# A change to a kernel

A Trainium2 kernel in Tile. Each change is traced through the code before it is run; then its result is given, and at the end why.

## The inputs

From the reference program:

~~~python
D_MODEL = 1024
BATCH = 1
SEQ = 2048
DEPTH = 1
DEC_BATCH = 8
DEC_SEQ = 16
PAST_LEN = 2048
CHUNK = 64
S5_GROUP = 16
S5_GROUPS = 32
S5_WIDTH = S5_GROUP * S5_GROUPS
S5_STATE = 64
LRU_WIDTH = D_MODEL
LRU_HEADS = 16
LRU_HEAD_DIM = LRU_WIDTH // LRU_HEADS
LRU_C = 8.0
CONV_W = 4
IN_COLS = 2 * S5_WIDTH + 2 * LRU_WIDTH + 2 * D_MODEL
EPS = 1e-6
DT_MIN = 1e-3
DT_MAX = 1e-1
kernel_name = 'hybrid_s5_rglru_stream_step'
~~~

The reference program's inputs, by name, type and shape:

~~~text
x_prompt: float32 [1, 2048, 1024]
x_sample: float32 [8, 16, 1024]
state_s5: float32 [1, 8, 32, 64, 2]
state_lru: float32 [1, 8, 1024]
state_conv: float32 [1, 8, 3, 1024]
ln_gain: float32 [1, 1024]
w_in: float32 [1, 1024, 5120]
s5_lambda_re: float32 [1, 32, 64]
s5_lambda_im: float32 [1, 32, 64]
s5_log_dt: float32 [1, 32]
s5_b_re: float32 [1, 32, 64, 16]
s5_b_im: float32 [1, 32, 64, 16]
s5_c_re: float32 [1, 32, 16, 64]
s5_c_im: float32 [1, 32, 16, 64]
s5_d: float32 [1, 32, 16]
w_glu: float32 [1, 512, 512]
b_glu: float32 [1, 512]
conv_w: float32 [1, 4, 1024]
conv_b: float32 [1, 1024]
lru_wa: float32 [1, 16, 64, 64]
lru_ba: float32 [1, 16, 64]
lru_wx: float32 [1, 16, 64, 64]
lru_bx: float32 [1, 16, 64]
lru_lambda: float32 [1, 1024]
w_pa: float32 [1, 512, 1024]
w_pb: float32 [1, 1024, 1024]
w_out: float32 [1, 1024, 1024]
final_gain: float32 [1024]
~~~

## The kernel

This version passes the check below. Parts that the changes do not touch are left out, as marked.

~~~python
import math
from contextlib import ExitStack
import numpy as np
import concourse.bass as bass
from concourse import mybir
F32 = mybir.dt.float32
F16 = mybir.dt.float16
I32 = mybir.dt.int32
AF = mybir.ActivationFunctionType
ALU = mybir.AluOpType
MUL, ADD, SUB, MAX, MIN = ALU.mult, ALU.add, ALU.subtract, ALU.max, ALU.min
PSUM = bass.MemoryType.PSUM
DRAM = bass.MemoryType.DRAM
P = 128
D = 1024
KB = D // P
SEQ = 2048
NS, SS = 8, 16
# ... lines 19 to 25 stand in the diff
C_UA, C_ZA, C_UB, C_ZB, C_GA, C_GB = 0, 512, 1024, 2048, 3072, 4096
WS = 2.0 ** 8
YS = 2.0 ** 4
LS = 2.0 ** -5
US = 2.0 ** 6
WBS = 2.0 ** 12
VS = 2.0 ** 8
WCS = 2.0 ** 8
# ... lines 34 to 36 left out
def build(tc, I, O):
    nc = tc.nc
    V, S, G, PE, SP = nc.vector, nc.scalar, nc.gpsimd, nc.tensor, nc.sync
    def tt(out, a, b, op):
        V.tensor_tensor(out=out, in0=a, in1=b, op=op)
    def stt(out, a, s, b, op0, op1):
        V.scalar_tensor_tensor(out=out, in0=a, scalar=s, in1=b, op0=op0, op1=op1)
    def ts(out, a, s1, s2=None, op0=MUL, op1=None):
        if op1 is None:
            V.tensor_scalar(out=out, in0=a, scalar1=s1, scalar2=None, op0=op0)
        else:
            V.tensor_scalar(out=out, in0=a, scalar1=s1, scalar2=s2, op0=op0, op1=op1)
    def act(out, a, f, **kw):
# ... lines 50 to 57 stand in the diff
        cp = es.enter_context(tc.tile_pool(name="cp", bufs=1))
        wp = es.enter_context(tc.tile_pool(name="wp", bufs=1))
        def ps(tag, shape=(P, 512)):
            bufs = {"mm": 4, "a": 2, "b": 2}[tag]
            return psp.tile(list(shape), F32, tag=tag, name="ps_" + tag, bufs=bufs)
# ... lines 63 to 67 left out
        SP.dma_start(out=ident, in_=I["c_ident"])
        sgn = cp.tile([P, 1], F32, name="sgn")
        hpi = cp.tile([P, 1], F32, name="hpi")
        V.memset(hpi, math.pi / 2)
# ... lines 72 to 78 left out
        uD = dr.tile([512 * 8, 544], F16, name="uD")
        parD = dr.tile([16, P, NPAR], F32, name="parD")
        kpD = dr.tile([16, 2, 16, 2, 384], F16, name="kpD")
# ... lines 82 to 84 left out
        w_in = I["w_in"][0]
        def wcol(ap, c, nk):
            return ap[:, c:c + P].rearrange("(k p) c -> p k c", p=P)[:, 0:nk]
        def wsplit(dst, raw, nk):
            scopy(dst[:, 0:nk, 0], raw[:, 0:nk], WS)
            stt(dst[:, 0:nk, 1], raw[:, 0:nk], WS, dst[:, 0:nk, 0], MUL, SUB)
        class Stream:
            def __init__(self, jobs):
                self.jobs, self.raw, self.sp, self.nl, self.ns = jobs, {}, {}, 0, 0
            def load(self):
                if self.nl < len(self.jobs):
                    src, nk = self.jobs[self.nl]
                    r = wp.tile([P, KB, P], F32, tag="wraw", name="wraw", bufs=2)
                    SP.dma_start(out=r[:, 0:nk], in_=src)
                    self.raw[self.nl] = r
                    self.nl += 1
            def split(self):
                if self.ns < len(self.jobs):
                    w = wp.tile([P, KB, 2, P], F16, tag="wsp", name="wsp", bufs=3)
# ... lines 104 to 116 stand in the diff
            V.reciprocal(out=r, in_=r)
            ts(ss, ss, 1.0 / D, EPS, MUL, ADD)
            tt(t, r, r, MUL)
            tt(t, t, ss, MUL)
            ts(t, t, -0.5, 1.5, MUL, ADD)
            tt(r, r, t, MUL)
        hT = []
        def gemm(p, W, rhs, nk):
            for k in range(nk):
                xh, xl = rhs(k)
                PE.matmul(p, lhsT=W[:, k, 0], rhs=xh, start=(k == 0), stop=False)
                PE.matmul(p, lhsT=W[:, k, 0], rhs=xl, start=False, stop=False)
                PE.matmul(p, lhsT=W[:, k, 1], rhs=xh, start=False, stop=(k == nk - 1))
        def proj(W, n, tag="mm"):
            w = TILES[n][1]
            p = ps(tag)[:, :w]
            gemm(p, W, lambda k: (hT[n][:, k, 0], hT[n][:, k, 1]), KB)
            return p
        def transp(out, in_):
            k = in_.shape[0]
            PE.matmul(out, lhsT=in_, rhs=ident[0:k, 0:k], start=True, stop=True, is_transpose=True)
        hctx = ExitStack()
        hp = hctx.enter_context(tc.tile_pool(name="hp", bufs=1))
        for n, (t0, w) in enumerate(TILES):
            hT.append(hp.tile([P, KB, 2, w], F16, name=f"hT{n}"))
        jobs = []
        for b in range(8):
            jobs.append((wcol(w_in, C_UB + P * b, KB), KB))
            jobs.append((wcol(w_in, C_ZB + P * b, KB), KB))
        for m in range(8):
            jobs.append((wcol(w_in, C_GB + P * m, KB), KB))
            jobs.append((wcol(I["w_pb"][0], P * m, KB), KB))
        for j in [("z", 0), ("z", 1), ("g", 0), ("z", 2), ("g", 1), ("z", 3), ("g", 2), ("g", 3)]:
            if j[0] == "z":
                jobs.append((wcol(w_in, C_ZA + P * j[1], KB), KB))
            else:
                jobs.append((wcol(I["w_glu"][0], P * j[1], 4), 4))
        pa_order = [("g", 0), ("p", 0), ("g", 1), ("p", 1), ("g", 2), ("p", 2), ("g", 3), ("p", 3),
                    ("g", 4), ("p", 4), ("g", 5), ("g", 6), ("g", 7), ("p", 5), ("p", 6), ("p", 7)]
        for j in pa_order:
            if j[0] == "g":
                jobs.append((wcol(w_in, C_GA + P * j[1], KB), KB))
            else:
                jobs.append((wcol(I["w_pa"][0], P * j[1], 4), 4))
        ws = Stream(jobs)
        x_p, x_s = I["x_prompt"][0], I["x_sample"].rearrange("b t d -> (b t) d")
        def xrows(t0):
            return x_p[t0:t0 + P] if t0 < SEQ else x_s[t0 - SEQ:t0 - SEQ + P]
        with ExitStack() as p1x:
            p1 = p1x.enter_context(tc.tile_pool(name="p1", bufs=1))
            xts = {}
            def load_x(n):
                t0, w = TILES[n]
                for i in range(w // P):
                    xt = p1.tile([P, D], F32, tag="xt", name="xt", bufs=4)
                    SP.dma_start(out=xt, in_=xrows(t0 + P * i))
                    xts[n, i] = xt
            rowg = p1.tile([8, P], F32, name="rowg")
            SP.dma_start(out=rowg, in_=I["ln_gain"][0].rearrange("(b c) -> b c", c=P))
# ... lines 176 to 178 left out
            for m in range(2):
                r = wp.tile([P, KB, P], F32, tag="wraw", name="wraw", bufs=2)
                SP.dma_start(out=r, in_=wcol(w_in, C_UA + P * m, KB))
                wraws.append(r)
            SP.dma_start(out=sgn, in_=I["c_sgn"])
            rows = p1.tile([68, P], F32, name="rows")
            for r0, r1, src in ((32, 40, I["conv_b"][0]), (56, 64, I["lru_lambda"][0]), (64, 68, I["b_glu"][0])):
                SP.dma_start(out=rows[r0:r1], in_=src.rearrange("(b c) -> b c", c=P))
            SP.dma_start(out=rows[0:32], in_=I["conv_w"][0].rearrange("k (b c) -> (k b) c", c=P))
            SP.dma_start(out=rows[40:48], in_=I["lru_ba"][0].rearrange("(b h) c -> b (h c)", h=2))
            SP.dma_start(out=rows[48:56], in_=I["lru_bx"][0].rearrange("(b h) c -> b (h c)", h=2))
# ... lines 190 to 214 stand in the diff
                    pt = ps("ab"[k % 2])[:, :w]
                    for i in range(w // P):
                        transp(pt[:, P * i:P * i + P], xts[n, i][:, P * k:P * k + P])
                    act(hT[n][:, k, 0], pt, AF.Copy, scale=ln_c[:, k:k + 1])
                    stt(hT[n][:, k, 1], pt, ln_c[:, k:k + 1], hT[n][:, k, 0], MUL, SUB)
            uE = [p1.tile([P, 8, 2, 2, NC], F16, name=f"uE{m}") for m in range(4)]
            def evac_ua(m, n, p):
                t0, w = TILES[n]
                c0, c1 = t0 // Q, (t0 + w) // Q
                pv = p.rearrange("p (c j t) -> p j t c", j=2, t=8)
                for j in range(2):
                    scopy(uE[m][:, :, 0, j, c0:c1], pv[:, j], US / WS)
                for j in range(2):
                    stt(uE[m][:, :, 1, j, c0:c1], pv[:, j], US / WS, uE[m][:, :, 0, j, c0:c1], MUL, SUB)
            def params():
                pp = ps("a")
                transp(pp[:, 0:68], rows)
                V.tensor_copy(out=PC[:, 8:76], in_=pp[:, 0:68])
                ts(HB, PC[:, 48:68], 0.5)
                ts(HB[:, 16:20], bg_c, 0.5)
                sp_t = p1.tile([P, 6, 8], F32, name="sp_t")
# ... lines 236 to 241 stand in the diff
                tt(z2, zz, zz, MUL)
                V.memset(acc, 1.0 / 19)
                for k in range(8, -1, -1):
                    tt(acc, acc, z2, MUL)
                    ts(acc, acc, 1.0 / (2 * k + 1), op0=ADD)
                tt(acc, acc, zz, MUL)
                ts(t8, lam_c, -1.0, 0.0, MUL, MAX)
                stt(acc, acc, 2.0, t8, MUL, ADD)
# ... lines 250 to 259 stand in the diff
                ld = p1.tile([48, 2], F32, name="ld")
                SP.dma_start(out=ld[32:48], in_=I["s5_log_dt"][0].rearrange("(q g) -> q g", g=2))
                V.tensor_copy(out=R3[32:48].rearrange("q (g p) -> q g p", g=2),
                              in_=ld[32:48, :, None].to_broadcast([16, 2, 64]))
                bst = p1.tile([P, 32, 16], F32, name="bst")
                bsw = p1.tile([P, 32, 16], F32, name="bsw")
                bre, bim = (I[k][0].rearrange("g p h -> p g h") for k in ("s5_b_re", "s5_b_im"))
                SP.dma_start(out=bst[0:64], in_=bre)
                SP.dma_start(out=bst[64:128], in_=bim)
                SP.dma_start(out=bsw[0:64], in_=bim)
                SP.dma_start(out=bsw[64:128], in_=bre)
                cn = p1.tile([P, 2, 4, 2, 64], F32, name="cn")
                cre, cim = (I[k][0].rearrange("(a g) h p -> (g h) a p", a=4) for k in ("s5_c_re", "s5_c_im"))
                SP.dma_start(out=cn[:, 0, :, 0], in_=cre)
                SP.dma_start(out=cn[:, 0, :, 1], in_=cim)
                SP.dma_start(out=cn[:, 1, :, 0], in_=cim)
                SP.dma_start(out=cn[:, 1, :, 1], in_=cre)
                yield
                pp = ps("a")
                transp(pp[:, 0:48], R3)
                SQ = p1.tile([P, 48, 16], F32, name="SQ")
                free = list(range(48))
                def nt(k=1):
# ... lines 283 to 285 left out
                pr3 = nt(3)
# ... lines 287 to 289 left out
                def pexp(out, x):
                    n, r, a = nt(), nt(), nt()
                    ts(x, x, -87.0, 88.0, MAX, MIN)
                    ts(n, x, 1.0 / math.log(2.0), MAGIC, MUL, ADD)
                    ts(n, n, -MAGIC, op0=ADD)
                    stt(r, n, -0.693359375, x, MUL, ADD)
                    stt(r, n, 2.12194440e-4, r, MUL, ADD)
                    V.memset(a, 1.0 / 5040)
                    for f in (720, 120, 24, 6, 2, 1, 1):
                        tt(a, a, r, MUL)
                        ts(a, a, 1.0 / f, op0=ADD)
                    ts(n, n, 127.0, 8388608.0, ADD, MUL)
                    V.tensor_copy(out=r.bitcast(I32), in_=n)
                    tt(out, a, r, MUL)
                dt_ = nt()
                tmp = nt()
# ... lines 306 to 311 stand in the diff
                yield
                ang2 = nt(2)
                kq = nt(2)
                tt(ang2[:, 0], lim, dt_, MUL)
                def reduce_(a, k):
                    ts(k, a, 0.5 / math.pi, MAGIC, MUL, ADD)
                    ts(k, k, -MAGIC, op0=ADD)
                    for c in (6.28125, 1.93405151367e-3, 1.25566021e-6):
                        stt(a, k, -c, a, MUL, ADD)
                reduce_(ang2[:, 0], kq[:, 0])
                ts(ang2[:, 1], ang2[:, 0], 16.0)
                reduce_(ang2[:, 1], kq[:, 1])
                ts(ang2, ang2, 3.1415925, -3.1415925, MIN, MAX)
                sn, cs = nt(2), nt(2)
# ... lines 326 to 331 stand in the diff
                tt(lr, mag, cs[:, 0], MUL)
                tt(li, mag, sn[:, 0], MUL)
                den, nr, t1_, t2_ = nt(), nt(), nt(), nt()
                tt(t1_, lre, lre, MUL)
# ... lines 336 to 338 left out
                ts(nr, lr, -1.0, op0=ADD)
# ... lines 340 to 345 left out
                tt(ci, t1_, t2_, SUB)
                tt(ci, ci, den, MUL)
                yield
                m16 = nt()
# ... lines 350 to 354 left out
                stk = p1.tile([P, 4, 16, 2], F32, name="stk")
# ... lines 356 to 359 left out
                pw = p1.tile([P, 2, 32, 17], F32, name="pw")
                V.memset(pw[:, 0, :, 0:1], 1.0)
                V.memset(pw[:, 1, :, 0:1], 0.0)
                e2 = p1.tile([P, 2, 16, 64], F32, name="e2")
                ef = e2.rearrange("p r q c -> p (r q c)")
                pwt = ef[:, 0:512].rearrange("p (r g e) -> p r g e", r=2, g=32)
                V.tensor_copy(out=pw[:, :, :, 1], in_=stk[:, 0:2])
                def cmul(o_r, o_i, ar, ai, br, bi, t1, t2):
                    tt(t1, ar, br, MUL)
                    tt(t2, ai, bi, MUL)
                    tt(o_r, t1, t2, SUB)
                    tt(t1, ar, bi, MUL)
                    tt(t2, ai, br, MUL)
                    tt(o_i, t1, t2, ADD)
                yield
                k = 1
                while k < 16:
                    br, bi = (pw[:, r, :, k:k + 1].to_broadcast([P, 32, k]) for r in range(2))
                    cmul(pw[:, 0, :, k + 1:2 * k + 1], pw[:, 1, :, k + 1:2 * k + 1],
                         pw[:, 0, :, 1:k + 1], pw[:, 1, :, 1:k + 1], br, bi, pwt[:, 0, :, 0:k], pwt[:, 1, :, 0:k])
                    k *= 2
                    yield
                yield
                ts(bsw[0:64], bsw[0:64], -1.0)
# ... lines 384 to 390 left out
                tt(bsw, bt[:, 2], bt[:, 3], SUB)
                yield
                cc = p1.tile([P, 2, 512], F32, name="cc")
                for i in range(2):
                    pp = ps("a")
                    for a in range(4):
                        transp(pp[:, P * a:P * a + P], cn[:, i, a].rearrange("p r x -> p (r x)"))
                    ts(cc[:, i], pp, sgn if i == 0 else -1.0)
                yield
                et = p1.tile([P, 2, 16, P], F32, name="et")
                un = nt(2)
                t1_ = nt()
# ... lines 403 to 405 left out
                ts(t1_, t1_, -0.5, 1.5, MUL, ADD)
                V.memset(et[:, 0, :, 0:1], 1.0)
                V.memset(et[:, 1, :, 0:1], 0.0)
                tt(et[:, 0, :, 1], cs[:, 1], t1_, MUL)
                tt(et[:, 1, :, 1], sn[:, 1], t1_, MUL)
                k = 1
# ... lines 412 to 419 stand in the diff
                pv = parD.rearrange("q p x -> p q x")
                G.dma_start(out=pv[:, :, O_PR:O_PR + 34], in_=pw[:, 0].rearrange("p (q g) e -> p q (g e)", g=2))
                G.dma_start(out=pv[:, :, O_PI:O_PI + 34], in_=pw[:, 1].rearrange("p (q g) e -> p q (g e)", g=2))
                for o, src in ((O_B, bst), (O_BS, bsw)):
                    G.dma_start(out=pv[:, :, o:o + 32], in_=src.rearrange("p (q g) h -> p q (g h)", g=2))
                for o, src in ((O_C, cc[:, 0]), (O_CS, cc[:, 1])):
                    G.dma_start(out=pv[:, :, o:o + 32], in_=src.rearrange("p (q x) -> p q x", x=32))
                G.dma_start(out=pv[:, :, O_ER:O_ER + P], in_=et[:, 0])
                G.dma_start(out=pv[:, :, O_EI:O_EI + P], in_=et[:, 1])
                m16c = p1.tile([P, 16], F32, name="m16c")
                V.tensor_copy(out=m16c, in_=m16)
                G.dma_start(out=pv[:, :, O_M], in_=m16c)
            prep = params()
            def split_ua(m):
                w = p1.tile([P, KB, 2, P], F16, name=f"wua{m}")
                wsplit(w, wraws[m], KB)
                wua.append(w)
                if m < 2:
# ... lines 438 to 467 stand in the diff
            for _ in prep:
                pass
        gctx = ExitStack()
        gp = gctx.enter_context(tc.tile_pool(name="gp", bufs=1, side="right", reuse_waits="tile"))
        NSMALL = 17
        slots = 51
        def gt(shape, dt=F32, name="g"):
            return gp.tile(list(shape), dt, tag="g", name=name, bufs=slots)
        def wt(n, dt=F32, name="g", extra=()):
            w = TILES[n][1]
            if n == NT - 1:
                return gp.tile([P] + list(extra) + [w], dt, tag="s", name=name, bufs=NSMALL)
            return gt([P] + list(extra) + [w], dt, name)
# ... lines 481 to 486 left out
        SP.dma_start(out=rows2, in_=I["state_lru"][0].rearrange("s (b c) -> (s b) c", c=P))
        rows3 = [gt([96, P], F32, name=f"rows3{i}") for i in range(2)]
        cst = I["state_conv"][0].rearrange("s k (b c) -> (s k b) c", c=P)
        for i in range(2):
            SP.dma_start(out=rows3[i], in_=cst[96 * i:96 * i + 96])
        def lru_states():
            pp = ps("b")
# ... lines 494 to 496 left out
            ts(lrs[:, 0:64], pp[:, 0:64], LS)
# ... lines 498 to 503 left out
        def load_bd(b):
            r = wbd[b % 2]
            for i, k in enumerate(("lru_wa", "lru_wx")):
                for h in range(2):
                    SP.dma_start(out=r[64 * h:64 * h + 64, i, 64 * h:64 * h + 64], in_=I[k][0, 2 * b + h])
        def split_bd(b):
            w = gt([P, 2, 2, P], F16, name="wbs")
# ... lines 511 to 515 left out
        st = {}
        def conv_tile(b, n, p):
            t0, w = TILES[n]
            cw = [PC[:, 8 + 8 * k + b:9 + 8 * k + b] for k in range(4)]
            cb = PC[:, 40 + b:41 + b]
            xc = wt(n, name="xc")
            if n < NT - 1:
                ub = gt([P, 3 + w], name="ub")
                if n == 0:
                    V.memset(ub[:, 0:3], 0.0)
                else:
                    V.tensor_copy(out=ub[:, 0:3], in_=st["ub"][:, w:w + 3])
                scopy(ub[:, 3:], p, 1.0 / WS)
                st["ub"] = ub
                if n == NT - 2:
                    V.tensor_copy(out=CT[:, 0, :, b], in_=ub[:, w:w + 3])
                src = [ub[:, k:k + w] for k in range(4)]
                xo = xc
            else:
                ub = gt([P, NS, 3 + SS], name="ub")
                V.tensor_copy(out=ub[:, :, 0:3], in_=CS[:, :, :, b])
                scopy(ub[:, :, 3:], p.rearrange("p (s t) -> p s t", s=NS), 1.0 / WS)
                V.tensor_copy(out=CT[:, 1:, :, b], in_=ub[:, :, SS:SS + 3])
                src = [ub[:, :, k:k + SS] for k in range(4)]
                xo = xc.rearrange("p (s t) -> p s t", s=NS)
# ... lines 541 to 550 stand in the diff
            out = []
            for i, tag in enumerate("ab"):
                p = ps(tag)[:, :w]
# ... lines 554 to 566 stand in the diff
            stt(q, a, 1.0, q, ADD, MUL)
            st[b, n] = (a, pt, q)
        def root_tile(b, n):
            pt = st[b, n][1]
            act(pt, pt, AF.Sqrt, scale=(0.5 * LS) ** 2)
        def scan_tile(b, n):
            a, pt, q = st[b, n]
            if n < NT - 1:
                w = TILES[n][1]
                tt(q, q, pt, MUL)
                prev = st.get(("h", b, n - 1))
                V.tensor_tensor_scan(out=q, data0=a, data1=q, initial=0.0 if n == 0 else prev[:, w - 1:w],
                                     op0=MUL, op1=ADD)
                if n == NT - 2:
                    ts(LL[:, 0, b:b + 1], q[:, w - 1:w], 1.0 / LS)
                st["h", b, n] = q
            else:
                ax, gx = gt([P, NS, SS + 1], name="ax"), gt([P, NS, SS + 1], name="gx")
                V.memset(ax[:, :, 0:1], 0.0)
                scopy(ax[:, :, 1:], a.rearrange("p (s t) -> p s t", s=NS))
                V.tensor_copy(out=gx[:, :, 0], in_=H0[:, :, b])
                tt(gx[:, :, 1:], q.rearrange("p (s t) -> p s t", s=NS), pt.rearrange("p (s t) -> p s t", s=NS), MUL)
# ... lines 589 to 591 left out
                ts(LL[:, 1:, b], gx[:, :, SS], 1.0 / LS)
                st["h", b, n] = gx
        def silu_tile(b, n, p):
            sz = wt(n, name="sz")
            act(sz, p, AF.Tanh, scale=0.5 / WS)
            stt(sz, sz, 1.0, p, ADD, MUL)
            st["z", b, n] = sz
        def y_tile(b, n):
            h, sz = st.pop(("h", b, n)), st.pop(("z", b, n))
            if n < NT - 1:
# ... lines 602 to 604 left out
                tt(szv, h[:, :, 1:], szv, MUL)
            y = wt(n, F16, "y", (2,))
            scopy(y[:, 0], sz)
            tt(y[:, 1], sz, y[:, 0], SUB)
            Y[b, n] = y
# ... lines 610 to 642 stand in the diff
        h0n, dn, e16 = sm[:, 0:256], sm[0:16, 256:320], sm[0:64, 320:336]
        dT = sm[0:64, 336:352]
        kadd = gt([64, 16, 16], name="kadd")
        V.memset(dn, 0.0)
        s5d = I["s5_d"][0].rearrange("(q g) h -> q g h", g=2)
        SP.dma_start(out=dn[:, 0:16], in_=s5d[:, 0])
        SP.dma_start(out=dn[:, 48:64], in_=s5d[:, 1])
        SP.dma_start(out=h0n, in_=I["state_s5"][0].rearrange("s (q g) p r -> (s q) (g p r)", g=2))
        SP.dma_start(out=e16, in_=I["c_e16"])
        def s5_init(_):
            pp = ps("b")
# ... lines 654 to 657 left out
            ts(h0s, pp[:, 0:256].rearrange("p (r s q) -> p r q s", r=2, s=NS), VS)
# ... lines 659 to 661 left out
        def s5_load(q):
            par = gt([P, NPAR], name="par")
            SP.dma_start(out=par, in_=parD[q])
            u = gt([P, 2, 2, 2, NC], F16, name="u")
            SP.dma_start(out=u.rearrange("p g l j c -> p g (l j c)"),
                     in_=uD[256 * q:256 * q + 256].rearrange("(g p) x -> p g x", g=2))
            sv[q] = {"par": par, "u": u}
        def s5_mats(q):
# ... lines 670 to 676 left out
            for nm, pr_, pi_, m1, m2 in (("wb", O_PR, O_PI, O_B, O_BS), ("wc", O_PR, O_PI, O_C, O_CS)):
                w_, t = gt([P, 2, 2, 16, 8], name=nm), gt([P, 2, 2, 16, 8], name="t")
                for dst, po, mo in ((w_, pr_, m1), (t, pi_, m2)):
# ... lines 680 to 734 left out
        def s5_pe2(q):
# ... lines 736 to 742 left out
            for g in range(2):
                for r in range(2):
                    src, dst = p[64 * r:64 * r + 64, g], v[64 * g:64 * g + 64, r]
# ... lines 746 to 769 left out
            for g in range(2):
                for r in range(2):
                    dst, src = hst[64 * r:64 * r + 64, g], hh[64 * g:64 * g + 64, :, r]
# ... lines 773 to 777 left out
        def s5_pe3(q):
# ... lines 779 to 781 left out
            for g in range(2):
# ... lines 783 to 794 left out
                sc = 1.0 / (VS * WCS)
# ... lines 796 to 816 left out
        def out_states():
# ... lines 818 to 828 left out
            G.dma_start(out=O["lru_s"][0].rearrange("s (b c) -> (s b) c", c=P), in_=so[8:72, 0])
            cpv = O["conv_p"][0].rearrange("s k (b c) -> (s k b) c", c=P)
            csv = O["conv_s"][0].rearrange("s k (b c) -> (s k b) c", c=P)
            G.dma_start(out=cpv, in_=so[0:24, 1])
            G.dma_start(out=csv[0:104], in_=so[24:128, 1])
            G.dma_start(out=csv[104:192], in_=so[0:88, 2])
        def out_states2():
# ... lines 836 to 839 left out
            tt(a[:, 0], a[:, 0], b2[:, 0], SUB)
# ... lines 841 to 847 left out
        def out_states3(so2):
            pl = ps("b")
# ... lines 850 to 853 left out
            for r in range(2):
                ts(o1[:, :, r], pl[:, P * r:P * r + P], 1.0 / VS)
                ts(o2[:, :, r], pl[0:16, 256 + P * r:384 + P * r], 1.0 / VS)
            G.dma_start(out=O["s5_s"][0].rearrange("s (q g) p r -> (s q) (g p r)", g=2), in_=o1.rearrange("p x r -> p (x r)"))
            G.dma_start(out=O["s5_p"][0, 0].rearrange("(q g) p r -> q (g p r)", g=2), in_=o2.rearrange("p x r -> p (x r)"))
        for v in sorted(x for x in visits if x < 0):
            for f, q in visits.pop(v):
                f(q)
        vi = 0
        def visit():
            nonlocal vi
# ... lines 865 to 873 stand in the diff
                g = wt(n, name="gb")
# ... lines 875 to 880 stand in the diff
                G.dma_start(out=mbD[m, :, t0:t0 + w], in_=g)
                if n < NT - 1:
# ... lines 883 to 888 stand in the diff
                t = gt([P, 8, 2, 32], name="ya")
                SP.dma_start(out=t.rearrange("p t j c -> p (t j c)"),
                             in_=yDp[n, 1024 * m:1024 * m + 1024].rearrange("(p t) x -> p (t x)", t=8))
            else:
                t = gp.tile([P, 8, 2, 8], F32, tag="s", name="ya", bufs=NSMALL)
                SP.dma_start(out=t.rearrange("p t j c -> p (t j c)"),
# ... lines 895 to 897 left out
        def ya_split(m, n):
            ya = ya_load(m, n)
            t = wt(n, F16, "yh", (2,))
            tv = [t[:, l].rearrange("p (c j t) -> p j t c", j=2, t=8) for l in range(2)]
            yv = ya.rearrange("p t j c -> p j t c")
            for j in range(2):
                scopy(tv[0][:, j], yv[:, j])
            for j in range(2):
                tt(tv[1][:, j], yv[:, j], tv[0][:, j], SUB)
# ... lines 907 to 909 left out
        def za_tile(m, n, p):
            t = wt(n, name="qz")
            act(t, p, AF.Tanh, scale=0.5 / WS)
            stt(t, t, 1.0, p, ADD, MUL)
            qz[m, n] = t
        yA = {}
        def glu_tile(m, n, p, ya):
            g = wt(n, name="gl")
            act(g, p, AF.Tanh, scale=0.5 / WS, bias=HB[:, 16 + m:17 + m])
            gv = g.rearrange("p (c j t) -> p j t c", j=2, t=8)
            yv = ya.rearrange("p t j c -> p j t c")
            for j in range(2):
                stt(gv[:, j], gv[:, j], 1.0, yv[:, j], ADD, MUL)
            z = qz.pop((m, n))
            stt(z, z, YS / (4.0 * WS), g, MUL, MUL)
            y = wt(n, F16, "yA", (2,))
            scopy(y[:, 0], z)
            tt(y[:, 1], z, y[:, 0], SUB)
            yA[m, n] = y
        ji = 32
        for kind, m in [("z", 0), ("z", 1), ("g", 0), ("z", 2), ("g", 1), ("z", 3), ("g", 2), ("g", 3)]:
            W = ws.take(ji)
            ji += 1
            for n in range(NT):
                w = TILES[n][1]
                if kind == "z":
                    p = proj(W, n)
                    if m < 2:
                        for mm in (2 * m, 2 * m + 1):
                            ya_split(mm, n)
                    za_tile(m, n, p)
                else:
                    ya = ya_load(m, n)
# ... lines 943 to 948 stand in the diff
                out_states3(so2)
        M = {}
        tg = {}
        mbt = {}
        order = [(m, n) for kind, m in pa_order if kind == "p" for n in range(NT)]
        nmb = 0
        def mb_load():
            nonlocal nmb
            if nmb < len(order):
                m, n = order[nmb]
                t0, w = TILES[n]
                t = wt(n, name="mb")
                SP.dma_start(out=t, in_=mbD[m, :, t0:t0 + w])
# ... lines 962 to 967 stand in the diff
            if (kind, m) == ("p", 5):
# ... lines 969 to 981 stand in the diff
                    p = proj(W, n)
                    g = wt(n, name="ga")
                    act(g, p, AF.Tanh, scale=0.5 / WS)
                    tg[m, n] = g
                else:
                    mb_load()
                    p = ps("mm")[:, :w]
                    gemm(p, W, lambda k: (yA[k, n][:, 0], yA[k, n][:, 1]), 4)
                    g, mb = tg.pop((m, n)), mbt.pop((m, n))
                    stt(g, g, 1.0, p, ADD, MUL)
                    tt(g, g, mb, ADD)
                    y = wt(n, F16, "m", (2,))
                    sc = YS / (2.0 * YS * WS)
# ... lines 995 to 1000 stand in the diff
        def xload(t0):
            xt = wop.tile([P, D], F32, tag="xo", name="xo", bufs=4)
            SP.dma_start(out=xt, in_=xrows(t0))
            return xt
        tl = [(n, i) for n in range(NT) for i in range(TILES[n][1] // P)]
        xo = {j: xload(TILES[n][0] + P * i) for j, (n, i) in enumerate(tl[:2])}
        for j, (n, i) in enumerate(tl):
            t0 = TILES[n][0] + P * i
            if j + 2 < len(tl):
# ... lines 1010 to 1034 stand in the diff
        ("conv_p", (1, 1, 3, D)), ("s5_s", (1, NS, 32, 64, 2)), ("lru_s", (1, NS, D)), ("conv_s", (1, NS, 3, D))]
def consts():
    sg = np.ones((P, 1), np.float32)
    sg[64:] = -1.0
    e = np.zeros((64, 16), np.float32)
    for p in list(range(16)) + list(range(48, 64)):
        e[p, p % 16] = 1.0
    return {"c_ident": np.eye(P, dtype=np.float32), "c_sgn": sg, "c_e16": e}
def kernel(**inputs):
    import concourse.bacc as bacc
    import concourse.tile as tile
    from concourse.bass_utils import run_bass_kernel_spmd
    arrays = {k: np.ascontiguousarray(v) for k, v in inputs.items()}
    arrays.update(consts())
    nc = bacc.Bacc("TRN2", target_bir_lowering=False, num_devices=1)
    ins = {k: nc.dram_tensor(k, a.shape, mybir.dt.from_np(a.dtype), kind="ExternalInput").ap()
# ... lines 1051 to 1057 stand in the diff
~~~

## The check

Each version is built for the chip and then run in the instruction-level simulator with its race detector on. The run must end, and the outputs must be finite and agree with the reference within bounds. A version can fail by a data race, a semaphore race, a deadlock, NaN or inf, wrong values, a read of memory that it has not written, or a refusal by the build. The simulator fills memory that was never written with NaN and refuses most reads of bytes that still belong to an earlier tile. Tile gives a tile its slot at its first write; tiles of one tag take their slots in the order in which the code first writes them, while other ready work may be reordered; a deadlock over slots is found when the kernel is built.

## Change 1, to the kernel above

~~~diff
--- before.py
+++ after.py
@@ -19,7 +19,6 @@
 T = SEQ + NS * SS
 TILES = [(0, 512), (512, 512), (1024, 512), (1536, 512), (2048, 128)]
 NT = len(TILES)
-ENGINES = {mybir.EngineType.PE, mybir.EngineType.SP, mybir.EngineType.Pool}
 Q = 16
 NC = T // Q
 EPS = 1e-6
@@ -50,8 +49,6 @@
         S.activation(out=out, in_=a, func=f, **kw)
     def scopy(out, a, scale=1.0):
         act(out, a, AF.Copy, scale=scale)
-    bctx = ExitStack()
-    bctx.enter_context(tc.manual_schedule(engines={mybir.EngineType.Activation}))
     with ExitStack() as es:
         psp = es.enter_context(tc.tile_pool(name="psp", bufs=1, space=PSUM))
         dr = es.enter_context(tc.tile_pool(name="dr", bufs=1, space=DRAM))
@@ -104,13 +101,15 @@
                     wsplit(w, self.raw.pop(self.ns), self.jobs[self.ns][1])
                     self.sp[self.ns] = w
                     self.ns += 1
-            def take(self, i):
-                while self.ns < min(i + 2, len(self.jobs)):
-                    while self.nl < min(self.ns + 2, len(self.jobs)):
-                        self.load()
-                    self.split()
+            def step(self):
                 while self.nl < min(self.ns + 2, len(self.jobs)):
                     self.load()
+                self.split()
+                while self.nl < min(self.ns + 2, len(self.jobs)):
+                    self.load()
+            def take(self, i):
+                while self.ns <= i:
+                    self.step()
                 return self.sp.pop(i)
         def rstd(r, ss, t):
             act(r, ss, AF.Sqrt, scale=1.0 / D, bias=epsb)
@@ -190,25 +189,20 @@
             pp = ps("a")
             transp(pp[:, 0:8], rowg)
             V.tensor_copy(out=ln_c, in_=pp[:, 0:8])
-            def norm_tile(n, each=False):
-                t0, w = TILES[n]
-                nt = w // P
-                st = p1.tile([P, 12], F32, tag="st", name="st", bufs=2)
-                for i in range(nt):
-                    jk = p1.tile([P, D], F16, tag="jk", name="jk", bufs=1)
-                    act(jk, xts[n, i], AF.Square, accum_out=st[:, i:i + 1])
-                    if each:
-                        rstd(st[:, 4 + i:5 + i], st[:, i:i + 1], st[:, 8 + i:9 + i])
-                        ts(xts[n, i], xts[n, i], st[:, 4 + i:5 + i])
-                if each:
-                    return
+            def norm_sums(n, i, st):
+                jk = p1.tile([P, D], F16, tag="jk", name="jk", bufs=1)
+                act(jk, xts[n, i], AF.Square, accum_out=st[:, i:i + 1])
+            def norm_scale(n, st):
+                nt = TILES[n][1] // P
                 rstd(st[:, 4:4 + nt], st[:, 0:nt], st[:, 8:8 + nt])
                 for i in range(nt):
                     xt = xts[n, i]
                     if i % 2:
+                        act(xt, xt, AF.Copy, scale=st[:, 4 + i:5 + i])
+                    else:
                         ts(xt, xt, st[:, 4 + i:5 + i])
-                    else:
-                        act(xt, xt, AF.Copy, scale=st[:, 4 + i:5 + i])
+            def stats():
+                return p1.tile([P, 12], F32, tag="st", name="st", bufs=2)
             def trans_tile(n, ks=range(KB)):
                 t0, w = TILES[n]
                 for k in ks:
@@ -236,6 +230,7 @@
                 al, ee, zz, z2, acc, t8 = (sp_t[:, i] for i in range(6))
                 stt(al, lam_c, -1.0, lam_c, MUL, MAX)
                 act(ee, al, AF.Exp, scale=-1.0)
+                yield
                 ts(t8, ee, 2.0, op0=ADD)
                 V.reciprocal(out=t8, in_=t8)
                 tt(zz, ee, t8, MUL)
@@ -250,10 +245,6 @@
                 ts(SPL[:, 0], acc, 2.0)
                 ts(SPL[:, 1], acc, -4.0)
                 yield
-                zt = p1.tile([P, 8, P], F16, name="zt")
-                V.memset(zt, 0.0)
-                G.dma_start(out=kpD.rearrange("q g h l x -> (q g h l) x")[:, 0:P].rearrange("(a r) x -> a r x", r=8),
-                            in_=zt)
                 R3 = p1.tile([48, P], F32, name="R3")
                 SP.dma_start(out=R3[0:16], in_=I["s5_lambda_re"][0].rearrange("(q g) p -> q (g p)", g=2))
                 SP.dma_start(out=R3[16:32], in_=I["s5_lambda_im"][0].rearrange("(q g) p -> q (g p)", g=2))
@@ -306,6 +297,10 @@
                 V.tensor_copy(out=tmp, in_=ldt)
                 pexp(dt_, tmp)
                 yield
+                zt = p1.tile([P, 8, P], F16, name="zt")
+                V.memset(zt, 0.0)
+                G.dma_start(out=kpD.rearrange("q g h l x -> (q g h l) x")[:, 0:P].rearrange("(a r) x -> a r x", r=8),
+                            in_=zt)
                 mag = nt()
                 tt(tmp, lre, dt_, MUL)
                 pexp(mag, tmp)
@@ -326,6 +321,7 @@
                 act(sn, ang2, AF.Sin)
                 stt(kq, ang2, -1.0, ang2, MUL, MAX)
                 act(cs, kq, AF.Sin, scale=-1.0, bias=hpi)
+                yield
                 yield
                 prm = nt(4)
                 lr, li, cr, ci = (prm[:, i] for i in range(4))
@@ -412,8 +408,16 @@
                 while k < 127:
                     w = min(k, 127 - k)
                     br, bi = (et[:, r, :, k:k + 1].to_broadcast([P, 16, w]) for r in range(2))
-                    cmul(et[:, 0, :, k + 1:k + w + 1], et[:, 1, :, k + 1:k + w + 1],
-                         et[:, 0, :, 1:w + 1], et[:, 1, :, 1:w + 1], br, bi, e2[:, 0, :, 0:w], e2[:, 1, :, 0:w])
+                    ar, ai = et[:, 0, :, 1:w + 1], et[:, 1, :, 1:w + 1]
+                    t1, t2 = e2[:, 0, :, 0:w], e2[:, 1, :, 0:w]
+                    tt(t1, ar, br, MUL)
+                    tt(t2, ai, bi, MUL)
+                    tt(et[:, 0, :, k + 1:k + w + 1], t1, t2, SUB)
+                    if k > 32:
+                        yield
+                    tt(t1, ar, bi, MUL)
+                    tt(t2, ai, br, MUL)
+                    tt(et[:, 1, :, k + 1:k + w + 1], t1, t2, ADD)
                     k *= 2
                     yield
                 yield
@@ -438,30 +442,37 @@
                     r = wp.tile([P, KB, P], F32, tag="wraw", name="wraw", bufs=2)
                     SP.dma_start(out=r, in_=wcol(w_in, C_UA + P * (m + 2), KB))
                     wraws.append(r)
-            norm_tile(0, True)
+            st = stats()
+            for i in range(4):
+                norm_sums(0, i, st)
+                rstd(st[:, 4 + i:5 + i], st[:, i:i + 1], st[:, 8 + i:9 + i])
+                ts(xts[0, i], xts[0, i], st[:, 4 + i:5 + i])
             split_ua(0)
             trans_tile(0)
             for n in range(NT):
-                if n + 1 < NT:
+                more = n + 1 < NT
+                if more:
                     load_x(n + 1)
                 for m in range(4):
                     p = proj(wua[m], n)
+                    evac_ua(m, n, p)
                     if n == 0 and m < 3:
                         split_ua(m + 1)
-                    evac_ua(m, n, p)
-                    if n + 1 < NT:
+                    if more:
                         if m == 0:
-                            norm_tile(n + 1)
-                        if m >= 1:
-                            trans_tile(n + 1, ((0, 1), (2, 3, 4), (5, 6, 7))[m - 1])
-                    if n >= 1 or m == 3:
+                            st = stats()
+                            for i in range(TILES[n + 1][1] // P):
+                                norm_sums(n + 1, i, st)
+                        if m == 1:
+                            norm_scale(n + 1, st)
+                        if m >= 2:
+                            trans_tile(n + 1, range(4 * m - 8, 4 * m - 4))
+                    if n or m:
                         next(prep, None)
-                        if n >= 2:
+                        if n > 1 and m in (0, 3):
                             next(prep, None)
-                    if n == 3 and m >= 2:
-                        ws.load()
-                        if m == 3:
-                            ws.split()
+                    if n == 3 and m == 2:
+                        ws.step()
             for m in range(4):
                 G.dma_start(out=uD[1024 * m:1024 * m + 1024].rearrange("(p t) x -> p (t x)", t=8),
                             in_=uE[m].rearrange("p t l j c -> p (t l j c)"))
@@ -541,10 +552,11 @@
             ts(xo, src[0], cw[0], cb, MUL, ADD)
             for k in range(1, 4):
                 stt(xo, src[k], cw[k], xo, MUL, ADD)
-            xs = wt(n, F16, "xs", (2,))
+            st[b, n] = (xc, wt(n, F16, "xs", (2,)))
+        def conv_split(b, n):
+            xc, xs = st[b, n]
             scopy(xs[:, 0], xc)
             tt(xs[:, 1], xc, xs[:, 0], SUB)
-            st[b, n] = (xc, xs)
         def gates_pe(b, n):
             w = TILES[n][1]
             xc, xs = st[b, n]
@@ -554,13 +566,17 @@
                 gemm(p, wbs[b][:, i:i + 1], lambda k: (xs[:, 0], xs[:, 1]), 1)
                 out.append(p)
             return out
-        def gates_post(b, n, pr, pi):
-            xc, xs = st[b, n]
-            c = slice(b, b + 1)
-            pt, q, a = wt(n, name="pt"), wt(n, name="q"), wt(n, name="a")
+        def gates_a(b, n, pr, pi):
+            xc = st[b, n][0]
+            pt, q = wt(n, name="pt"), wt(n, name="q")
             act(pt, pr, AF.Tanh, scale=0.5 / WS, bias=HB[:, b:b + 1])
             act(q, pi, AF.Tanh, scale=0.5 / WS, bias=HB[:, 8 + b:9 + b])
             ts(pt, pt, 1.0, 0.0, ADD, MAX)
+            st[b, n] = (xc, pt, q)
+        def gates_b(b, n):
+            xc, pt, q = st[b, n]
+            c = slice(b, b + 1)
+            a = wt(n, name="a")
             act(a, pt, AF.Exp, scale=SPL[:, 1, c])
             act(pt, pt, AF.Tanh, scale=SPL[:, 0, c])
             stt(q, q, 1.0, xc, ADD, MUL)
@@ -610,33 +626,41 @@
         for b in range(8):
             W = ws.take(2 * b)
             for n in range(NT):
-                conv_tile(b, n, proj(W, n))
-                if b == 0 and n == 2:
+                p = proj(W, n)
+                g = gates_pe(b, n - 2) if n >= 2 else None
+                conv_tile(b, n, p)
+                if g:
+                    gates_a(b, n - 2, *g)
+                conv_split(b, n)
+                if g:
+                    gates_b(b, n - 2)
+                if b == 0 and n == 1:
                     lru_states()
-                if n >= 2:
-                    gates_post(b, n - 2, *gates_pe(b, n - 2))
-            W = ws.take(2 * b + 1)
+                if n == 0:
+                    ws.step()
             if b + 1 < 8:
                 split_bd(b + 1)
                 if b + 2 < 8:
                     load_bd(b + 2)
+            W = ws.take(2 * b + 1)
             for n in range(2):
                 p = proj(W, n)
                 g = gates_pe(b, n + 3)
                 silu_tile(b, n, p)
-                gates_post(b, n + 3, *g)
+                gates_a(b, n + 3, *g)
+                gates_b(b, n + 3)
             for n in range(NT):
                 root_tile(b, n)
             p = proj(W, 2)
             for n in range(NT):
                 scan_tile(b, n)
             silu_tile(b, 2, p)
+            ws.step()
             for n in range(3):
                 y_tile(b, n)
             for n in range(3, NT):
                 silu_tile(b, n, proj(W, n))
                 y_tile(b, n)
-        bctx.close()
         hv = gt([P, 2, 2, 16, NS], name="hv")
         h0s, vss = hv[:, 0], hv[:, 1]
         sm = gt([P, 544], name="sm")
@@ -865,9 +889,8 @@
             for f, q in visits.pop(vi, ()):
                 f(q)
             vi += 1
+        W, W2 = ws.take(16), ws.take(17)
         for m in range(8):
-            W = ws.take(16 + 2 * m)
-            W2 = ws.take(17 + 2 * m)
             for n in range(NT):
                 t0, w = TILES[n]
                 p = proj(W, n)
@@ -875,6 +898,8 @@
                 act(g, p, AF.Tanh, scale=0.5 / WS)
                 if n < NT - 1:
                     visit()
+                if n == 2:
+                    ws.step()
                 p = ps("mm")[:, :w]
                 gemm(p, W2, lambda k: (Y[k, n][:, 0], Y[k, n][:, 1]), KB)
                 stt(g, g, 1.0, p, ADD, MUL)
@@ -883,6 +908,8 @@
                     visit()
             if m == 0:
                 out_states()
+            if m < 7:
+                W, W2 = ws.take(18 + 2 * m), ws.take(19 + 2 * m)
         assert not visits, visits
         def ya_load(m, n):
             if n < NT - 1:
@@ -943,6 +970,8 @@
                     p = ps("mm")[:, :w]
                     gemm(p, W, lambda k: (yh[k, n][:, 0], yh[k, n][:, 1]), 4)
                     glu_tile(m, n, p, ya)
+                if n == 1:
+                    ws.step()
             if (kind, m) == ("z", 0):
                 so2 = out_states2()
             elif (kind, m) == ("z", 1):
@@ -962,6 +991,14 @@
                 mbt[m, n] = t
                 nmb += 1
         mb_load()
+        wks = []
+        def split_wo(k):
+            r = wp.tile([P, D], F32, tag="wraw", name="wraw", bufs=2)
+            SP.dma_start(out=r, in_=I["w_out"][0, P * k:P * k + P])
+            for h in range(2):
+                c = slice(512 * h, 512 * h + 512)
+                scopy(wo[:, k, 0, c], r[:, c], WS)
+                stt(wo[:, k, 1, c], r[:, c], WS, wo[:, k, 0, c], MUL, SUB)
         for kind, m in pa_order:
             W = ws.take(ji)
             ji += 1
@@ -969,13 +1006,7 @@
                 hctx.close()
                 wop = hctx.enter_context(tc.tile_pool(name="wop", bufs=1))
                 wo = wop.tile([P, KB, 2, D], F16, name="wo")
-                for k in range(KB):
-                    r = wp.tile([P, D], F32, tag="wraw", name="wraw", bufs=2)
-                    SP.dma_start(out=r, in_=I["w_out"][0, P * k:P * k + P])
-                    for h in range(2):
-                        scopy(wo[:, k, 0, 512 * h:512 * h + 512], r[:, 512 * h:512 * h + 512], WS)
-                        stt(wo[:, k, 1, 512 * h:512 * h + 512], r[:, 512 * h:512 * h + 512], WS,
-                            wo[:, k, 0, 512 * h:512 * h + 512], MUL, SUB)
+                wks = list(range(KB))
             for n in range(NT):
                 w = TILES[n][1]
                 if kind == "g":
@@ -995,6 +1026,10 @@
                     scopy(y[:, 0], g, sc)
                     stt(y[:, 1], g, sc, y[:, 0], MUL, SUB)
                     M[m, n] = y
+                if n == 1:
+                    ws.step()
+                if wks:
+                    split_wo(wks.pop(0))
         gain = wop.tile([P, D], F32, name="gain")
         SP.dma_start(out=gain, in_=I["final_gain"][None, :].to_broadcast([P, D]))
         sc = 1.0 / (YS * WS)
@@ -1010,25 +1045,29 @@
                 xo[j + 2] = xload(TILES[tl[j + 2][0]][0] + P * tl[j + 2][1])
             x = xo.pop(j)
             st_ = cp.tile([P, 4], F32, tag="st2", name="st2", bufs=3)
-            for h in range(2):
-                p = ps("mm")
-                for k in range(KB):
-                    lh = [M[k, n][:, l, P * i:P * i + P] for l in range(2)]
-                    PE.matmul(p, lhsT=lh[0], rhs=wo[:, k, 0, 512 * h:512 * h + 512], start=(k == 0), stop=False)
-                    PE.matmul(p, lhsT=lh[0], rhs=wo[:, k, 1, 512 * h:512 * h + 512], start=False, stop=False)
-                    PE.matmul(p, lhsT=lh[1], rhs=wo[:, k, 0, 512 * h:512 * h + 512], start=False, stop=(k == KB - 1))
-                xh = x[:, 512 * h:512 * h + 512]
-                stt(xh, p, sc, xh, MUL, ADD)
-                jk = wop.tile([P, 512], F16, tag="jk2", name="jk2", bufs=2)
-                act(jk, xh, AF.Square, accum_out=st_[:, h:h + 1])
-            tt(st_[:, 0:1], st_[:, 0:1], st_[:, 1:2], ADD)
-            rstd(st_[:, 3:4], st_[:, 0:1], st_[:, 2:3])
-            stt(x, x, st_[:, 3:4], gain, MUL, MUL)
             if t0 < SEQ:
                 dst = O["y_prompt"][0, t0:t0 + P]
             else:
                 dst = O["y_sample"].rearrange("b t d -> (b t) d")
-            G.dma_start(out=dst, in_=x)
+            for h in range(2):
+                c = slice(512 * h, 512 * h + 512)
+                p = ps("mm")
+                for k in range(KB):
+                    lh = [M[k, n][:, l, P * i:P * i + P] for l in range(2)]
+                    PE.matmul(p, lhsT=lh[0], rhs=wo[:, k, 0, c], start=(k == 0), stop=False)
+                    PE.matmul(p, lhsT=lh[0], rhs=wo[:, k, 1, c], start=False, stop=False)
+                    PE.matmul(p, lhsT=lh[1], rhs=wo[:, k, 0, c], start=False, stop=(k == KB - 1))
+                stt(x[:, c], p, sc, x[:, c], MUL, ADD)
+                jk = wop.tile([P, 512], F16, tag="jk2", name="jk2", bufs=2)
+                act(jk, x[:, c], AF.Square, accum_out=st_[:, h:h + 1])
+                tt(x[:, c], x[:, c], gain[:, c], MUL)
+            tt(st_[:, 0:1], st_[:, 0:1], st_[:, 1:2], ADD)
+            rstd(st_[:, 3:4], st_[:, 0:1], st_[:, 2:3])
+            act(x[:, 0:512], x[:, 0:512], AF.Copy, scale=st_[:, 3:4])
+            ts(x[:, 512:], x[:, 512:], st_[:, 3:4])
+            for h in range(2):
+                c = slice(512 * h, 512 * h + 512)
+                G.dma_start(out=dst[:, c], in_=x[:, c])
         gctx.close()
         hctx.close()
 OUTS = [("y_prompt", (1, SEQ, D)), ("y_sample", (NS, SS, D)), ("s5_p", (1, 1, 32, 64, 2)), ("lru_p", (1, 1, D)),
@@ -1051,7 +1090,7 @@
            for k, a in arrays.items()}
     outs = {k: nc.dram_tensor("o_" + k, s, F32, kind="ExternalOutput").ap() for k, s in OUTS}
     with tile.TileContext(nc) as tc:
-        with tc.manual_schedule(engines=ENGINES):
+        with tc.manual_schedule():
             build(tc, ins, outs)
     r = run_bass_kernel_spmd(nc, [arrays], core_ids=[0])
     return tuple(r.results[0]["o_" + k] for k, _ in OUTS)
~~~

### Trace

1. The diff, hunk by hunk.
 - `ENGINES` and `bctx` go, and the outer context becomes `tc.manual_schedule()`, with no engine list.
 - `Stream.take` is rewritten around a new `step` (tags `wraw`, 2 buffers, and `wsp`, 3 buffers).
 - `norm_tile` becomes `norm_sums`, `norm_scale` and `stats` (tags `st`, `jk`).
 - `params` gets more `yield`s, `zt` and its DMA to `kpD` move later, and the last `cmul` is written out.
 - The p1 loop evacuates earlier, transposes in two portions, and calls `ws.step()` at n == 3, m == 2.
 - `conv_tile` loses its split to `conv_split`, and `gates_post` becomes `gates_a` and `gates_b`.
 - The b loop, the m loop, the z/g loop and the `pa_order` loop call `ws.step()` in mid-flight.
 - The `w_out` split becomes `split_wo(k)`, one call per n, on tag `wraw`.
 - The output loop multiplies by `gain` per half, scales each half on a different engine, and stores two halves.

2. Scheduling. Before, the named engines were PE, SP and Pool, with Activation held in order up to `bctx.close()`; the Vector engine was free throughout, and Activation was free afterwards. Now no list is given and the close is gone, so the code reads as all engines in written order to the end. A tile whose slot frees only through a later-written instruction that itself stands behind the tile's first write therefore has no reordering to rescue it. Each tag needs this test: at the first write of a new tile, is a slot already freed by instructions written earlier?

3. `Stream.step`, first trips. With ns = 0 and nl = 0, the loop `while self.nl < min(self.ns + 2, ...)` loads raw 0 and raw 1. `split` consumes raw 0 and ns = 1. The second loop loads raw 2 into raw 0's freed slot, so nl = 3. After every `step`, raws ns and ns+1 are loaded and unsplit: both `wraw` slots are occupied. Inside the stream that is sound, because each load follows the split that frees a slot.
 The p1 weights use the same tag. `split_ua(0)` loads number 2 and `split_ua(1)` loads number 3 after their predecessors' splits, and all four are split at n == 0, before the step at n == 3. That part closes.

4. `ns` through the phases. p1 leaves ns = 1. For b = 0, `take(0)` does nothing, the step at n == 0 gives 2, `take(1)` does nothing, and the later step gives 3. After b = 7, ns = 17. `take(16)` does nothing and `take(17)` gives 18. For m = 0 the step at n == 2 gives 19, and `take(18), take(19)` gives 20. At m = 7 ns is 32, then 33.
 For `wsp`, during one m the live tiles are W, W2 and the new split, which is three of three. The next split comes from `take(19 + 2 * m)`, after the final reads of W and W2 are written. That closes.

5. The z/g loop starts with ji = 32 and ns = 33. `take(32)` does not step, and the step at n == 1 gives 34. Each job i leaves ns = i + 2, so after job 39 ns = 41. `pa_order` starts at job 40 in the same pattern. `wsp` holds W plus the next one, so that closes too.

6. `split_wo`. It allocates `r = wp.tile([P, D], F32, tag="wraw", ..., bufs=2)`, so it shares the two slots of the stream. Is one free when the first call runs?
 - The total of jobs is 16 + 16 + 8 + 16 = 56.
 - In `pa_order`, `("p", 5)` has index 13, hence job 53.
 - Job 52 (`("g", 7)`) steps at its n == 1: raw 53 is split, ns = 54, and loads run to min(56, 56), so nl = 56. Raws 54 and 55 are resident and unsplit.
 - `W = ws.take(53)`: `while self.ns <= i` is 54 <= 53, false. No split.
 - `wks = list(range(KB))`, then n = 0: the p branch runs, `if n == 1` is false, and `if wks: split_wo(wks.pop(0))` runs.
 The first write of `r` is the SP DMA of `w_out` rows 0 to 127. It needs a slot, and both belong to raws 54 and 55. Raw 54's readers are `scopy(dst[:, 0:nk, 0], raw...)` and the `stt` in `wsplit`, written only in the `ws.step()` at n == 1 of this same job.

7. Can the step at n == 1 run first? Its `scopy` is on Activation, behind `split_wo(0)`'s `scopy(wo[:, k, 0, c], r[:, c], WS)`, which waits for the DMA into `r`. The DMA waits for raw 54 or 55 to be released. Raw 54 is released only after that later `scopy` and the Vector `stt`, which also stands behind `stt(wo[:, k, 1, c], ...)`. The cycle is: DMA of r, slot of raw 54, Activation order, DMA of r.
 As a check on the old code: `take(53)` there split up to ns = 55, leaving only raw 55 resident. One slot was free, and the eight `w_out` blocks could pass through it in turn. The new look-ahead removes that one slot.

8. The other places, briefly.
 - `st` in p1 is a tile and is rebound to `{}` before the conv functions run, while `norm_*` take it as a parameter. No name fault.
 - `gates_b` reads the `(xc, pt, q)` that `gates_a` stored, and `conv_split` reads the pair that `conv_tile` stored. In the b loop, tile n - 2 had its `conv_split` two trips before, so `gates_pe` finds written `xs`.
 - At n = 0 the p1 loop now evacuates before `split_ua(m + 1)`, whose result is used only on the next m.
 - For tile n + 1, sums, scale and transposes come at m = 0, 1 and 2 to 3, covering k = 0..7.
 - The `cmul` written out in `et` finishes the real part's use of `t1, t2` before the imaginary part overwrites them, and the new `yield` between keeps that order; `e2` has no other writer visible there.
 - The output loop takes the sum of squares from x before the `gain` multiplication, and both halves are then scaled by the same `st_[:, 3:4]`. The algebra is unchanged.
 - `gain` is DMA-written before the loop.

9. Weighing. The wait on a `wraw` slot does not depend on timing: counting gives two resident unsplit raws at the first `split_wo`, and in written order their release lies behind instructions that need the new tile. Nothing in the printed parts before it shows a fault. The one reservation is that `manual_schedule()` without arguments must hold Activation and Vector in order, which its form and the deletion of the engine list suggest. The forecast is a deadlock over the `wraw` slots, found at build.

Verdict before the run: it deadlocks (chance of passing: 6 in 100).

### Result

The version deadlocked.

~~~text
DeadlockException: Deadlock detected!
Tile wraw_12423 (needed by I-12424, InstDMACopy from kernel.py::997) is waiting for a slot of tag 'wraw' (without tag= or offset=, a tile's tag is its name) of pool 'wp' (bufs=2); all of that tag's slots are held by wraw_12175, wraw_12315.
If the tiles on a line above must be live at the same time, raise bufs= for their tag or give some of them another tag.
  line 1092, in kernel: with tile.TileContext(nc) as tc:
~~~

## Trying a fix

Step 6 found it. The message's `wraw_12423`, needed by I-12424, is the `r` of the first `split_wo`; holders `wraw_12175` and `wraw_12315` are raws 54 and 55. A repair must delay `split_wo` until `ws.step()` frees a slot; `ws.nl - ws.ns` counts unsplit raws.

~~~diff
--- before.py
+++ after.py
@@ -1029,5 +1029,5 @@
                 if n == 1:
                     ws.step()
-                if wks:
+                if wks and ws.nl - ws.ns < 2:
                     split_wo(wks.pop(0))
         gain = wop.tile([P, D], F32, name="gain")
~~~

At job 53, n == 0, the count is 56 - 54 = 2, so the call waits. The step at n == 1 leaves one; `split_wo` then reuses the freed slot. Four calls fall in job 53 and four in job 54, before the output loop, with no added memory. The `wsp` count stays within three. A hidden fault in the rewritten tail remains the main risk, but its visible slot counts close. Chance of passing: 88 in 100.

The patched version passed the check.

The pass confirms that holding `split_wo` back while `ws.nl - ws.ns` is 2 cures the build deadlock; the patched version was not run on a chip. It gives up the `split_wo` call at n == 0 of job 53, and the eight calls end at n == 3 of job 54. "A repair must delay `split_wo`" is too strong: a tag of its own for `r`, given the space, would also break the cycle.

## Why change 1 failed

The rule, from the code and the message: under in-order engines, a tile's first write needs a slot that is free, or one whose release does not itself wait for that write. Before the change `take(53)` split up to ns = 55 and left only raw 55 unsplit, so the eight `w_out` blocks could pass through the other slot in turn. The patch restores that one slot before the first call.

On a chip. The build stops while the instructions are being ordered, so no program exists and nothing reaches a chip.

The trace in hindsight. Steps 6 and 7 decided it; their counts (56 jobs, job 53, ns = 54, nl = 56) recount correctly, as does ns = 55 in the old `take(53)`.

Step 3, "After every `step`, raws ns and ns+1 are loaded and unsplit", is false at the end of the stream: at ns = 55 only raw 55 is left, at ns = 56 none. Step 3 also puts all four p1 splits at n == 0, though `split_ua(0)` is written before the loop over n. Step 8, "`e2` has no other writer visible there", holds only inside the `et` loop: `pwt` is a view of `e2`, and the earlier power loop passes it to `cmul` as scratch. None of these touches the finding.

Step 2's reading of `manual_schedule()` was inferred from its form; the deadlock supports it without proving it. Step 9 asks too much in saying that the call "must hold Activation and Vector in order": both engines read raw 54 in its split, so either one held in order closes the cycle of step 7. The trace named no second fault, and the patched version's pass showed none.

To carry over. When the instruction that frees a look-ahead load is moved later under in-order scheduling, count the resident tiles of its tag at every other use of that tag, and check that a slot is free there, or is freed by instructions that do not stand behind an instruction waiting for the new tile.
